# A change to a kernel

A Trainium2 kernel in Tile for eight cores. Each change is traced through the code before it is run; then its result is given, and at the end why.

## The inputs

From the reference program:

~~~python
D_MODEL = 2048
BATCH = 1
SEQ = 256
DEPTH = 1
PLE_DIM = 256
GDN_HEADS = 8
GDN_DK = 128
GDN_DV = 128
GDN_CONV = 4
GDN_CHUNK = 64
MOBA_HEADS = 8
MOBA_DH = 128
MOBA_BLOCK = 256
MOBA_TOPK = 3
MOBA_Q_BLOCK = 64
D_FF = -(-8 * D_MODEL // (3 * 256)) * 256
RMS_EPS = 1e-6
GDN_QK_W = GDN_HEADS * GDN_DK
GDN_V_W = GDN_HEADS * GDN_DV
MOBA_W = MOBA_HEADS * MOBA_DH
MIX_W = GDN_V_W + MOBA_W
IN_SPLITS = (GDN_QK_W, GDN_QK_W, GDN_V_W, GDN_V_W, GDN_HEADS, GDN_HEADS, MOBA_W, MOBA_W, MOBA_W)
IN_W = sum(IN_SPLITS)
CONV_W = 2 * GDN_QK_W + GDN_V_W
kernel_name = "hybrid_gdn_moba_parallel_heads"
_drawn_inputs = setup_float32
def setup_float32(seed: int = 0) -> dict:
    key = jax.random.key(0)
    ks = jax.random.split(key, 20)
    f32 = jnp.float32
    nrm = lambda k, shape, s: jax.random.normal(k, shape, f32) * s
    gain = lambda k, shape: 1.0 + 0.02 * jax.random.normal(k, shape, f32)
    dt = jnp.exp(jax.random.uniform(ks[6], (DEPTH, GDN_HEADS), f32, np.log(1e-3), np.log(1e-1)))
    return {
        "x": jax.random.normal(ks[0], (BATCH, SEQ, D_MODEL), f32),
        "p": jax.random.normal(ks[1], (DEPTH, BATCH, SEQ, PLE_DIM), f32),
        "attn_norm": gain(ks[2], (DEPTH, D_MODEL)),
        "w_in": nrm(ks[3], (DEPTH, D_MODEL, IN_W), D_MODEL ** -0.5),
        "conv_w": nrm(ks[4], (DEPTH, CONV_W, GDN_CONV), GDN_CONV ** -0.5),
        "A_log": jnp.log(jax.random.uniform(ks[5], (DEPTH, GDN_HEADS), f32, 1.0, 16.0)),
        "dt_bias": dt + jnp.log(-jnp.expm1(-dt)),
        "gdn_norm": gain(ks[7], (DEPTH, GDN_DV)),
        "q_norm": gain(ks[8], (DEPTH, MOBA_DH)),
        "k_norm": gain(ks[9], (DEPTH, MOBA_DH)),
        "w_o": nrm(ks[10], (DEPTH, MIX_W, D_MODEL), MIX_W ** -0.5),
        "ffn_norm": gain(ks[11], (DEPTH, D_MODEL)),
        "w_gate": nrm(ks[12], (DEPTH, D_MODEL, D_FF), D_MODEL ** -0.5),
        "w_up": nrm(ks[13], (DEPTH, D_MODEL, D_FF), D_MODEL ** -0.5),
        "w_down": nrm(ks[14], (DEPTH, D_FF, D_MODEL), D_FF ** -0.5),
        "ple_norm": gain(ks[15], (DEPTH, D_MODEL)),
        "w_ple_gate": nrm(ks[16], (DEPTH, D_MODEL, D_MODEL), D_MODEL ** -0.5),
        "w_ple_proj": nrm(ks[17], (DEPTH, PLE_DIM, D_MODEL), PLE_DIM ** -0.5),
    }
def setup_float32(seed=0):
    import zlib
    import numpy as np
    out = dict(_drawn_inputs(seed))
    spreads = {}
    factors = {'attn_norm': 4.014,
     'gdn_norm': 7.059,
     'q_norm': 8.0,
     'k_norm': 8.0,
     'ffn_norm': 12.793,
     'ple_norm': 200.0,
     'p': 8.0,
     'w_ple_gate': 8.0,
     'w_ple_proj': 8.0}
    for name, (base, spread) in spreads.items():
        noise = np.random.default_rng([zlib.crc32(name.encode()), seed]).standard_normal(out[name].shape)
        drawn = base * np.exp(spread * noise) if base else spread * noise
        out[name] = __import__('jax').numpy.asarray(drawn.astype(out[name].dtype))
    for name, factor in factors.items():
        out[name] = (out[name] * factor).astype(out[name].dtype)
    return out
def setup_inputs():
    return {k: jnp.asarray(v).astype(jnp.bfloat16) for k, v in setup_float32(0).items()}
~~~

## The kernel

This version passes the check below. Parts that the changes do not touch are left out, as marked.

~~~python
from concourse import mybir, bass
BF = mybir.dt.bfloat16
F16 = mybir.dt.float16
F32 = mybir.dt.float32
ACTF = mybir.ActivationFunctionType
ALU = mybir.AluOpType
AX = mybir.AxisListType
E8 = ("core_a", "core_b", "hbm")
GRP = [list(range(8))]
NEG = -1.0e30
def input_shard_spec():
    return {
        "A_log": (None, E8),
        "dt_bias": (None, E8),
        "w_o": (None, None, E8),
        "w_gate": (None, None, E8),
        "w_up": (None, None, E8),
        "w_down": (None, E8, None),
        "w_ple_gate": (None, None, E8),
        "w_ple_proj": (None, None, E8),
        "ffn_norm": (None, E8),
        "ple_norm": (None, E8),
    }
PACE = 6
ORDER = """
5 7 4 0 8 9 3 11 1 6 2 330 15 12 10 13 14 16 17 28 143 145 18 165 30 19 29 125 31 129 126 32 20 33 34 127 35 37 38 39 40 36 128 130 42 43 44 45 47 41
48 21 49 50 52 53 46 54 55 57 58 59 60 61 22 62 63 64 65 66 71 72 73 74 56 75 23 76 167 168 51 169 68 170 171 67 172 173 77 70 174 78 69 136 79 135
175 176 177 178 27 112 113 179 180 137 115 181 182 25 114 24 26 120 122 80 81 82 83 84 85 86 87 88 183 89 90 91 92 93 94 95 96 97 98 99 100 131 101
102 103 104 105 106 107 108 109 110 111 119 204 121 117 205 206 118 207 208 116 124 184 185 209 138 210 211 139 123 212 213 214 133 186 187 188 189
190 191 215 322 216 217 192 140 218 219 141 132 142 149 150 360 193 361 148 362 363 364 365 366 152 144 367 220 231 331 332 333 134 195 334 335 194
336 337 338 147 146 221 222 223 196 323 160 224 161 225 368 151 339 369 370 197 154 371 372 373 374 375 153 340 341 342 343 156 344 155 325 345 346
226 198 227 228 159 441 347 459 201 199 234 163 460 442 164 443 157 444 229 445 446 447 200 202 158 448 348 235 349 230 461 203 237 239 240 166 462
463 162 236 464 465 274 232 275 449 242 450 466 451 238 241 452 453 454 455 456 276 467 468 244 245 243 469 277 470 471 246 472 233 279 280 278 473
457 535 536 281 537 247 458 324 538 539 540 541 248 542 285 286 249 474 250 287 350 351 282 251 283 376 485 486 487 543 284 291 326 475 544 352 254
545 328 288 292 327 289 353 252 476 329 488 489 490 290 491 492 356 493 255 494 495 293 253 294 357 546 547 477 548 295 256 478 549 550 358 390 257
391 299 296 551 392 393 300 261 359 258 480 259 297 496 552 497 262 498 483 260 479 499 500 553 377 484 378 298 481 354 394 554 501 395 482 396 263
555 264 502 266 397 355 301 302 265 507 267 508 503 398 399 556 303 304 504 270 509 268 305 505 307 269 557 271 558 559 306 400 401 402 560 272 506
403 404 308 309 310 510 405 561 379 511 380 273 516 517 518 311 415 408 416 562 519 520 512 521 590 522 312 513 313 409 591 523 524 563 525 526 406
527 528 410 529 315 381 514 407 530 411 314 531 417 418 382 419 532 420 421 316 317 422 389 383 515 412 423 424 318 425 426 384 564 533 427 413 319
320 428 534 414 429 430 385 565 566 433 588 321 568 569 567 386 431 570 571 434 387 572 573 432 585 435 574 575 576 388 577 578 579 436 580 581 582
583 437 584 438 586 587 439 611 612 440 613 614 615 616 589 617 618 619 620 621 622 623 592 624 625 626 627 593 594 595 628 596 597 598 599 600 601
629 602 603 604 605 606 632 607 608 609 610 630 662 663 664 631 665 666 667 668 669 670 671 672 673 674 675 676 677 633 634 678 643 644 635 645 680
646 647 636 648 679 649 650 637 651 652 683 653 654 655 656 657 658 659 694 660 696 698 638 681 661 639 700 702 682 640 704 695 684 685 697 686 699
701 687 641 642 688 703 706 708 705 707 709 689 727 729 690 731 691 733 735 726 728 730 693 692 732 710 712 734 736 738 740 714 716 742 711 713 715
718 720 717 719 721 744 722 724 746 723 725 748 750 752 754 756 737 739 741 743 745 747 749 751 753 755 757
"""
BANKS = """
1 7 1 0 6 3 2 4 5 1 7 0 6 3 7 6 2 2 5 6 3 3 7 2 7 6 1 3 1 0 7 5 0 3 0 3 0 6 3 3 7 4 7 5 3 1 2 7 5 3 6 3 4 3 0 0 7 7 4 1 6 6 4 0 7 5 0 7 1 5 5 0 6 5 6
2 7 1 2 2 2 2 4 1 2 3 5 4 6 7 0 1 2 3
"""
ALT = """
113 116 118 120 135 146 147 148 201 233 236 246 251 260 265 269 287 290 295 311 321 457 475 482 484 501 506 532 534 564 567 587 610 641 660 661 679
692
"""
NW1 = 8
NW2 = 2
NW3 = 2
NWARM = 3
NW0 = 2
WG_ = (5, 7)
AG_ = (6,)
def kernel(tc, ins, outs):
    nc = tc.nc
    ops, alt, recording = [], {}, [True]
    class Rec:
        def __init__(self, key, eng):
            self.key, self.eng = key, eng
        def __getattr__(self, m):
            def f(*a, **k):
                ops.append((self.key, getattr(self.eng, m), a, k))
            return f
    V, S, P, T = Rec("V", nc.vector), Rec("S", nc.scalar), Rec("P", nc.gpsimd), Rec("T", nc.tensor)
    out = outs[0]
    x_d = ins["x"][0]
    win = ins["w_in"][0]
    pid = nc.sync.partition_id()
    pidp = nc.gpsimd.partition_id()
    with tc.sbuf_pool(name="sb", bufs=1) as sb:
        sa_cm = tc.sbuf_pool(name="sa", bufs=1)
        sa = sa_cm.__enter__()
        ps1_cm = tc.psum_pool(name="ps1", bufs=1)
        ps1 = ps1_cm.__enter__()
        banks = [ps1.tile([128, 512], F32, name=f"bank{i}") for i in range(8)]
        nbank = []
        bank_of = [int(w) for w in BANKS.split()]
        def bank(tag, n=512, dt=F32):
            nbank.append(tag)
            t = banks[bank_of[len(nbank) - 1]]
            return t[:, 0:n] if dt == F32 else t[:].bitcast(dt)[:, 0:n]
        def v3(ap, a):
            return ap.rearrange("p (a b) -> p a b", a=a)
        def dma(o, i):
            return nc.sync.dma_start(out=o, in_=i)
        xt = [sa.tile([128, 2048], BF, name=f"x{h}") for h in range(2)]
        arow = sa.tile([16, 128], BF, name="arow")
        w16 = sa.tile([128, 16, 16], BF, name="w16")
        alog = sa.tile([128, 2], BF, name="alog")
        convw = sa.tile([128, 3, 4], BF, name="convw")
        def load_in(name, base, parts=1):
            t = sa.tile([128, 16, 128], BF, name=name)
            n = 16 // parts
            for q in range(parts):
                dma(t[:, q * n:(q + 1) * n, :], win[q * n * 128:(q + 1) * n * 128, bass.ds(pid * 128 + base, 128)].rearrange("(k p) c -> p k c", p=128))
            return t
        dma(arow[:], ins["attn_norm"][0].rearrange("(k p) -> k p", p=128))
        for h in range(2):
            for c in range(2):
                dma(xt[h][:, c * 1024:(c + 1) * 1024], x_d[h * 128:(h + 1) * 128, c * 1024:(c + 1) * 1024])
        w_gk = load_in("w_gk", 1024, 2)
        with nc.allow_non_contiguous_dma(reason="small vectors"):
            dma(alog[:, 0:1], ins["A_log"][0:1, 0:1].to_broadcast([128, 1]))
            dma(alog[:, 1:2], ins["dt_bias"][0:1, 0:1].to_broadcast([128, 1]))
            dma(w16[:], win[:, 4096:4112].rearrange("(k p) c -> p k c", p=128))
            for i in range(3):
                dma(convw[:, i, :], ins["conv_w"][0][bass.ds(pid * 128 + 1024 * i, 128), :])
        w_gv = load_in("w_gv", 2048, 2)
        w_gq = load_in("w_gq", 0, 2)
        w_mk = load_in("w_mk", 5136, 2)
        w_mq = load_in("w_mq", 4112, 2)
        qkg = sb.tile([128, 2], BF, name="qkg")
        gdn_n = sb.tile([128, 1], BF, name="gdn_n")
        fnorm = sb.tile([128, 2], BF, name="fnorm")
        pnorm = sb.tile([128, 2], BF, name="pnorm")
        xown = sb.tile([128, 2, 256], BF, name="xown")
        with nc.allow_non_contiguous_dma(reason="small vectors"):
            dma(qkg[:, 0:1], ins["q_norm"][0].rearrange("(p o) -> p o", o=1))
            dma(qkg[:, 1:2], ins["k_norm"][0].rearrange("(p o) -> p o", o=1))
            dma(gdn_n[:], ins["gdn_norm"][0].rearrange("(p o) -> p o", o=1))
        w_gz = load_in("w_gz", 3072, 2)
        w_mv = load_in("w_mv", 6160, 4)
        with nc.allow_non_contiguous_dma(reason="small vectors"):
            dma(fnorm[:], ins["ffn_norm"][0].rearrange("(j p) -> p j", p=128))
            dma(pnorm[:], ins["ple_norm"][0].rearrange("(j p) -> p j", p=128))
        dma(xown[:], x_d[:, bass.ds(pid * 256, 256)].rearrange("(h p) c -> p h c", p=128))
        pace = []
        SYNC = mybir.DependencyInfo(mybir.DependencyClass.Sync, mybir.DependencyReason.DATA)
        def wdma(o, i, gates=()):
            d = nc.sync.dma_start(out=o, in_=i)
            for g in gates:
                tc.add_manual_dep(d.ins, g.name, SYNC, reason="let the exchange go first")
            if len(pace) >= PACE:
                tc.add_manual_dep(d.ins, pace[-PACE].ins.name, SYNC, reason="pace the weight stream")
            pace.append(d)
        w_o = sb.tile([128, 16, 256], BF, name="w_o")
        for q in range(2):
            wdma(w_o[:, q * 8:(q + 1) * 8, :], ins["w_o"][0][q * 1024:(q + 1) * 1024, :].rearrange("(k p) c -> p k c", p=128))
        wpp = sb.tile([128, 2, 256], BF, name="wpp")
        pt = sb.tile([128, 2, 256], BF, name="pt")
        CH = 352
        wg = [sb.tile([128, 16, CH], BF, name=f"wg{c}") for c in range(2)]
        wu = [sb.tile([128, 16, CH], BF, name=f"wu{c}") for c in range(2)]
        def ffn_load(c, a, b, gates=()):
            if c == 2:
                wdma(wpp[:], ins["w_ple_proj"][0].rearrange("(k p) c -> p k c", p=128), gates)
                wdma(pt[:], ins["p"][0, 0].rearrange("(h p) c -> p h c", p=128), gates)
                return
            n = (2, 4)[c]
            for i in range(a, b):
                kh = i // 2
                nm, t = (("w_gate", wg[c]), ("w_up", wu[c]))[i % 2]
                wdma(t[:, kh * n:(kh + 1) * n, :], ins[nm][0][kh * n * 128:(kh + 1) * n * 128, c * CH:(c + 1) * CH].rearrange("(k p) c -> p k c", p=128), gates if i - a < PACE else ())
        ffn_load(0, 0, 2)
        behind = {"o0": [(0, 2, 4)], "o1": [(0, 4, 5)], "h0": [(0, 5, 8)], "h1": [(0, 8, 16), (2, 0, 0), (1, 0, 8)]}
        ENG = mybir.EngineType
        def tile(shape, dt, name):
            return sa.tile(shape, dt, name=name)
        zb = tile([128, 512], BF, "zb")
        V.memset(zb[:], 0.0)
        mh = sb.tile([128, 16], F32, name="mh")
        V.memset(mh[:], -0.5)
        spd = sb.tile([128, 1], F32, name="spd")
        S.activation(out=spd[:], in_=mh[:, 0:1], func=ACTF.Softplus)
        ones32 = sb.tile([128, 128], F32, name="ones32")
        V.memset(ones32[:], 1.0)
        none16 = tile([128, 128], F16, "none16")
        V.memset(none16[:], -1.0)
        ones16 = tile([128, 128], F16, "ones16")
        V.memset(ones16[:], 1.0)
        oneb = tile([128, 128], BF, "oneb")
        V.memset(oneb[:], 1.0)
        raws = {}
        for nm in "kvq":
            raws[nm] = tile([128, 259], F16, f"raw{nm}")
            V.memset(raws[nm][:, 0:3], 0.0)
        idb = sb.tile([128, 128], BF, name="idb")
        id32 = sb.tile([128, 128], F32, name="id32")
        triu = tile([128, 128], F16, "triu")
        id16 = sb.tile([128, 128], F16, name="id16")
        id16x = sb.tile([128, 128], F16, name="id16x")
        mkLi = tile([128, 128], BF, "mkLi")
        mP = tile([128, 2, 128], F16, "mP")
        mOff = tile([128, 128], F16, "mOff")
        mInc = tile([128, 128], F16, "mInc")
        def sel(o, i, cmp, fill, step, cm, base=0, pat=None):
            P.affine_select(out=o, in_=i, pattern=pat or [[step, 128]], compare_op=cmp, fill=fill, base=base, channel_multiplier=cm)
        sel(idb[:], oneb[:], ALU.is_equal, 0.0, -1, 1)
        def warm(n):
            wm = bank("tp")
            for _ in range(n):
                T.matmul(wm, lhsT=zb[:, 0:128], rhs=zb[:], start=True, stop=True)
        warm(NWARM)
        sel(id32[:], ones32[:], ALU.is_equal, 0.0, -1, 1)
# ... lines 203 to 205 left out
        def f32of(t, n, name):
            o = sb.tile([128, n], F32, name=name)
            V.tensor_copy(o[:], t)
            return o
        def powm(o, i, n):
            P.tensor_tensor(out=o, in0=i, in1=mh[:, 0:n], op=ALU.pow)
        def rsq(o, ssq, n, inv, eps, name):
            t = sb.tile([128, n], F32, name=name)
            V.tensor_scalar(out=t[:], in0=ssq, scalar1=inv, scalar2=eps, op0=ALU.mult, op1=ALU.add)
            powm(o, t[:], n)
        def ts(eng, o, i, s1, s2=None, op0=ALU.mult, op1=ALU.mult):
            if s2 is None:
                eng.tensor_scalar(out=o, in0=i, scalar1=s1, scalar2=None, op0=op0)
                if recording and eng is V and op0 == ALU.mult:
                    alt[len(ops) - 1] = ("S", nc.scalar.activation, (), dict(out=o, in_=i, func=ACTF.Copy, scale=s1))
            else:
                eng.tensor_scalar(out=o, in0=i, scalar1=s1, scalar2=s2, op0=op0, op1=op1)
        def cp(eng, o, i):
            if eng is S:
                S.copy(out=o, in_=i)
            else:
                eng.tensor_copy(o, i)
            if recording:
                alt[len(ops) - 1] = ("V", nc.vector.tensor_copy, (o, i), {}) if eng is S else ("S", nc.scalar.copy, (), dict(out=o, in_=i))
        nscr = []
        def ssum(eng, o, i):
            nscr.append(tile([128, 128], BF, f"scr{len(nscr)}"))
            if eng is V:
                V.scalar_tensor_tensor(out=nscr[-1][:], in0=i, scalar=1.0, in1=i, op0=ALU.mult, op1=ALU.mult, accum_out=o)
            else:
                S.activation(out=nscr[-1][:], in_=i, func=ACTF.Square, accum_out=o)
        def mm(o, a, b, extra=None):
            T.matmul(o, lhsT=a, rhs=b, start=True, stop=extra is None)
            if extra is not None:
                T.matmul(o, lhsT=id16[:], rhs=extra, start=False, stop=True)
        E_ = (V, S)
# ... lines 242 to 255 left out
        def dgs(ci):
            for i in range(4 * ci, 4 * ci + 4):
                P.tensor_scalar(out=dg[:, i, :], in0=idb[:], scalar1=cwf[:, i:i + 1], scalar2=None, op0=ALU.mult)
# ... lines 259 to 261 left out
        alf = sb.tile([128, 2], F32, name="alf")
        P.tensor_copy(alf[:], alog[:])
        bap = bank("pj", 4)
        def ba_mm(h, a, b):
            for k in range(a, b):
                T.matmul(bap[:, 2 * h:2 * h + 2], lhsT=xnT[:, k, h * 128:(h + 1) * 128], rhs=wba[:, k, :], start=k == 0, stop=k == 15)
# ... lines 268 to 273 left out
        for g in range(8):
# ... lines 275 to 280 left out
            if g not in AG_:
                V.tensor_tensor(out=xnT[:, k0:k0 + 4, h * 128:(h + 1) * 128], in0=tp, in1=anf[:, k0:k0 + 4].unsqueeze(2).to_broadcast([128, 4, 128]), op=ALU.mult)
            else:
                for i in range(4):
                    S.activation(out=xnT[:, k0 + i, h * 128:(h + 1) * 128], in_=tp[:, i, :], func=ACTF.Copy, scale=anf[:, k0 + i:k0 + i + 1])
# ... lines 286 to 303 left out
        def sc_(eng, o, i, s1):
            S.activation(out=o, in_=i, func=ACTF.Copy, scale=s1)
            alt[len(ops) - 1] = ("V", nc.vector.tensor_scalar, (), dict(out=o, in0=i, scalar1=s1, scalar2=None, op0=ALU.mult))
        bc2 = lambda m: m.unsqueeze(1).to_broadcast([128, 2, 128])
        H = (slice(0, 128), slice(128, 256))
        def pch(w, both=False, h=0):
            pj = bank("pj", 256 if both else 128)
            for k in range(16):
                T.matmul(pj, lhsT=w[:, k, :], rhs=xnT[:, k, :] if both else xnT[:, k, H[h]], start=k == 0, stop=k == 15)
            return pj
        def ptok(w, h):
            pj = bank("pj", 128)
            for k in range(16):
                T.matmul(pj, lhsT=xnT[:, k, H[h]], rhs=w[:, k, :], start=k == 0, stop=k == 15)
            return pj
# ... lines 319 to 328 left out
        P.tensor_tensor(out=mOff[:], in0=lo[:], in1=mP[:, 0, :], op=ALU.subtract)
# ... lines 330 to 361 left out
        E12 = tile([128, 2, 2, 128], F16, "E12")
        for i, (op, sg) in enumerate(((ALU.max, -1.0), (ALU.min, 1.0))):
            for h in range(2):
                ts(V, d12[:, i, h, :], gBp[:, h, :], gc[:, h:h + 1], 0.0, op0=ALU.subtract, op1=op)
# ... lines 366 to 377 left out
        P.tensor_tensor(out=dM[:], in0=E12[:, 0], in1=bc2(mOff[:]), op=ALU.mult)
        sel(mInc[:], oneb[:], ALU.is_ge, 0.0, 1, -1)
        P.tensor_tensor(out=dQ[:], in0=E12[:, 1], in1=bc2(mInc[:]), op=ALU.mult)
        def conv_tok(w, nm, ci):
            pj = pch(w, both=True)
            V.tensor_tensor(out=raws[nm][:, 3:259], in0=pj, in1=rB[:], op=ALU.mult)
            cv = v3(bank("ch", 256), 2)
            for h in range(2):
                for j in range(4):
                    T.matmul(cv[:, h, :], lhsT=raws[nm][:, h * 128 + j:h * 128 + j + 128], rhs=dg[:, ci * 4 + j, :], start=j == 0, stop=j == 3)
            th = tile([128, 2, 128], F32, f"th{nm}")
            S.activation(out=th[:], in_=cv, func=ACTF.Tanh, scale=0.5)
            s2 = tile([128, 2, 128], F16, f"s2{nm}")
            V.scalar_tensor_tensor(out=s2[:], in0=th[:], scalar=1.0, in1=cv, op0=ALU.add, op1=ALU.mult)
            return s2
# ... lines 393 to 415 left out
        P.tensor_tensor(out=rkb1[:], in0=rk[:, 1:2], in1=beta[:, 1:2], op=ALU.mult)
        rkw = tile([128, 1], F32, "rkw")
        P.tensor_tensor(out=rkw[:], in0=rkb1[:], in1=egc1[:], op=ALU.mult)
        ts(V, B1[:, 128:256], s2k[:, 1, :], rkw[:])
        rkd = tile([128, 1], F32, "rkd")
        P.tensor_tensor(out=rkd[:], in0=rk[:, 0:1], in1=egd0[:], op=ALU.mult)
        kdec0 = tile([128, 128], F16, "kdec0")
        P.tensor_scalar(out=kdec0[:], in0=s2k[:, 0, :], scalar1=rkd[:], scalar2=None, op0=ALU.mult)
        Bs = (B0, B1)
        us = []
        def mm_add(h, o, ps, a, b):
            if h == 0:
                mm(ps, a, b)
                V.tensor_tensor(out=o, in0=ps, in1=b, op=ALU.add)
            else:
                mm(ps, a, b, b)
                cp(S, o, ps)
        for h in range(2):
            e = E_[h]
            G = v3(bank("ch", 256), 2)
            mm(G[:, 0, :], kT[:, h, 1, :], kT[:, h, 0, :])
            mm(G[:, 1, :], kT[:, h, 0, :], kT[:, h, 1, :])
            PP = tile([128, 2, 128], F16, f"P1_{h}")
            V.tensor_tensor(out=PP[:], in0=G, in1=dPP[:, h], op=ALU.mult)
            MO = tile([128, 128], F16, f"MO_{h}")
            V.tensor_tensor(out=MO[:], in0=G[:, 0, :], in1=dM[:, h, :], op=ALU.mult)
            Y = tile([128, 128], F16, f"Y1_{h}")
            P.tensor_tensor(out=Y[:], in0=PP[:, 1, :], in1=id16[:], op=ALU.add)
            for lev in range(3):
                np_ = 2 if lev < 2 else 1
                pp = v3(bank("ch", 128 * np_), np_)
                mm(pp[:, 0, :], PP[:, 1, :], PP[:, 0, :])
# ... lines 448 to 454 left out
                PP, Y = P2, Y2
# ... lines 456 to 459 left out
            N = tile([128, 2, 128], F16, f"N1_{h}")
# ... lines 461 to 463 left out
            X = tile([128, nb], F16, f"X0_{h}")
            cp(e, X[:], px)
            for lev in range(3):
                if lev < 2:
                    npl = 2 if lev == 0 else 1
                    pn = v3(bank("ch", 128 * npl), npl)
                    if npl == 2:
# ... lines 471 to 475 left out
                X2 = tile([128, nb], F16, f"X{lev + 1}_{h}")
                mm_add(h, X2[:], px, N[:, 0 if lev == 2 else 1, :], X[:])
                N, X = N2, X2
            us.append(X)
# ... lines 480 to 496 left out
        P.tensor_tensor(out=gqk[:], in0=qkgf[:, 0:1], in1=qkgf[:, 1:2], op=ALU.mult)
        gnf = tile([128, 1], F32, "gnf")
        P.tensor_copy(gnf[:], gdn_n[:])
        gnh = sb.tile([128, 1], F32, name="gnh")
        ts(P, gnh[:], gnf[:], 0.5)
        ones16b = sb.tile([128, 1], BF, name="onesb")
        V.memset(ones16b[:], 1.0)
        def tok_ssq(src, name):
            s_ = tile([128, 128], BF, f"tsq{name}")
            S.activation(out=s_[:], in_=src, func=ACTF.Square)
            p = bank("ch", 1)
            T.matmul(p, lhsT=s_[:], rhs=ones16b[:], start=True, stop=True)
            return p
# ... lines 510 to 530 left out
        P.tensor_tensor(out=qd1[:], in0=qT[:, 1, :], in1=eB[:], op=ALU.mult)
        zgs, oss = [], []
        osend = [sb.tile([128, 2, 128], F16, name=f"osend{h}") for h in range(2)]
        og = [sb.tile([128, 8, 2, 128], F16, name=f"og{h}") for h in range(2)]
        for h in range(2):
# ... lines 536 to 541 left out
            if h == 0:
                T.matmul(po, lhsT=qk[:, 0, :], rhs=u0[:], start=True, stop=True)
            else:
                T.matmul(po, lhsT=qd1[:], rhs=S1[:], start=True, stop=False)
                T.matmul(po, lhsT=qk[:, 1, :], rhs=u1[:], start=False, stop=True)
# ... lines 547 to 557 left out
        SC = 128 ** -0.5
# ... lines 559 to 578 left out
        for h in range(2):
# ... lines 580 to 603 left out
            pn = tile([128, 256], F16, f"pn{h}")
            ts(V, pn[:, 0:nk], pr[:, 0:nk], rs[:])
            tpp = v3(bank("ch", nk, F16), h + 1)
            for kk in range(h + 1):
                T.transpose(tpp[:, kk, :], pn[:, kk * 128:(kk + 1) * 128], id16[:])
            pT = tile([128, 2, 128], F16, f"pT{h}")
            cp(S, pT[:, 0:h + 1, :], tpp)
            pv = ptok(w_mv, h)
            if h == 0:
                ts(V, mv[:, 0, :], pv, rx[:, 0:1])
            else:
                sc_(S, mv[:, 1, :], pv, rx[:, 1:2])
            po = bank("ch", 128)
            for kk in range(h + 1):
                T.matmul(po, lhsT=mv[:, kk, :], rhs=pT[:, kk, :], start=kk == 0, stop=kk == h)
            cp(E_[h], osend[h][:, 1, :], po)
        def xchg(dst, src, stream, a2a, small=False):
            with tc.collective(replica_groups=GRP, shared_outs=[dst], sems=1, stream=stream) as cc:
                (recv,) = cc.sems
                if a2a:
                    inc = cc.remote_dma_broadcast_einops(dst, src, remote_sem=recv, rearrange="R p S f -> S p R f")
                else:
                    inc = cc.remote_dma_broadcast_einops(dst, src, remote_sem=recv, repeat="R p f -> S p R f")
                cc.wait_inc(recv, inc, acquire=[dst])
        def exchange(dst, src, stream, a2a=False, small=False):
            if emitted:
                xchg(dst, src, stream, a2a)
            else:
                ops.append(("X", xchg, (dst, src, stream, a2a, small), {}))
                wr[len(ops) - 1] = [i for i in range(len(ops) - 1) if ops[i][0] != "X" and out_of(ops[i]) == src.tensor.name]
        def out_of(o):
            w = o[3]["out"] if "out" in o[3] else o[2][0]
            return w.tensor.name
        wr = {}
        emitted = []
        def tile2(shape, dt, name):
            return sb.tile(shape, dt, name=name)
        bk = bank
        for h in range(2):
            exchange(og[h][:].rearrange("p r t c -> p r (t c)"), osend[h][:].rearrange("p t c -> p (t c)"), f"o{h}")
        fnf = tile2([128, 2], F32, "fnf")
        ts(V, fnf[:], fnorm[:], 1.0 / 16)
        pnf = tile2([128, 2], F32, "pnf")
        ts(V, pnf[:], pnorm[:], 1.0 / 1024)
        ptT = tile2([128, 2, 2, 128], BF, "ptT")
        pp05 = tile2([128, 2, 256], F32, "pp05")
        h1 = tile2([128, 2, 2, 128], F32, "h1")
        hss = [tile2([128, 2], F16, f"hss{h}") for h in range(2)]
        hsg = [tile2([128, 8, 2], F16, f"hsg{h}") for h in range(2)]
        hs_ = [tile2([128, 256], F16, f"hsend{h}") for h in range(2)]
        hg = [tile2([128, 8, 256], F16, f"hg{h}") for h in range(2)]
        sqt = [tile2([128, 2, 128], BF, f"sqt{h}") for h in range(2)]
        def ssq_out(psrc, dst, q):
            for j in range(2):
                S.activation(out=q[:, j, :], in_=psrc(j), func=ACTF.Square)
            pss = bk("pd", 1)
            for j in range(2):
                T.matmul(pss, lhsT=q[:, j, :], rhs=ones16b[:], start=j == 0, stop=j == 1)
            hl = dst.bitcast(BF)
            V.tensor_copy(hl[:, 0:1], pss)
            V.tensor_tensor(out=hl[:, 1:2], in0=pss, in1=hl[:, 0:1], op=ALU.subtract)
        def rnorm(src, scale, name):
            ss = tile2([128, 1], F32, f"nss{name}")
            V.reduce_sum(out=ss[:], in_=src.bitcast(BF), axis=AX.XY)
            t = tile2([128, 1], F32, f"nrt{name}")
            ts(V, t[:], ss[:], 1.0 / 2048, 1e-6, op1=ALU.add)
            r = tile2([128, 1], F32, f"nr{name}")
            powm(r[:], t[:], 1)
            rs = tile2([128, 2], F32, f"nrs{name}")
            ts(V, rs[:, 0:1], r[:], 0.5 * scale)
            ts(V, rs[:, 1:2], r[:], r[:], 0.5 * scale * scale / 16.0)
            return rs
        pgu = {}
        def gu(c, h, k0, k1):
            if k0 == 0:
                pgu[c, h] = (bk("pg", CH), bk("pu", CH))
            pg, pu = pgu[c, h]
            for k in range(k0, k1):
                lhs = hg[h][:, k // 2, (k % 2) * 128:(k % 2 + 1) * 128]
                T.matmul(pg, lhsT=lhs, rhs=wg[c][:, k, :], start=k == 0, stop=k == 15)
                T.matmul(pu, lhsT=lhs, rhs=wu[c][:, k, :], start=k == 0, stop=k == 15)
        rf = []
        for h in range(2):
            for j in range(2):
                pw = bank("ch", 128)
                for t in range(2):
                    for r in range(8):
                        T.matmul(pw, lhsT=w_o[:, t * 8 + r, j * 128:(j + 1) * 128], rhs=og[h][:, r, t, :], start=t == 0 and r == 0, stop=False)
                T.matmul(pw, lhsT=xown[:, h, j * 128:(j + 1) * 128], rhs=idb[:], start=False, stop=True)
                if j == 0:
                    sc_(S, hs_[h][:, 0:128], pw, fnf[:, 0:1])
                    cp(V, h1[:, h, 0, :], pw)
                else:
                    ts(V, hs_[h][:, 128:256], pw, fnf[:, 1:2])
                    cp(S, h1[:, h, 1, :], pw)
            exchange(hg[h][:], hs_[h][:], f"h{h}")
            ssq_out(lambda j: h1[:, h, j, :], hss[h][:], sqt[h])
            exchange(hsg[h][:], hss[h][:], f"o{h}", small=True)
            rf.append(rnorm(hsg[h][:], 16.0, f"f{h}"))
        for h in range(2):
            gu(0, h, 0, 16)
        order = [int(w) for w in ORDER.split()]
        for w in ALT.split():
            ops[int(w)] = alt[int(w)]
        ENGS = {ENG.PE, ENG.Activation, ENG.DVE}
        ms2_cm = tc.manual_schedule(engines=ENGS | {ENG.Pool})
        ms2_cm.__enter__()
        done = {}
        for i in order:
            key, f, a, k = ops[i]
            if key == "X" and not emitted:
                emitted.append(True)
                ms2_cm.__exit__(None, None, None)
                ms2_cm = tc.manual_schedule(engines=ENGS | {ENG.SP})
                ms2_cm.__enter__()
            done[i] = f(*a, **k)
            if key == "X" and not a[4]:
                for piece in behind[a[2]]:
                    ffn_load(*piece, gates=[done[j].ins for j in wr[i]])
        recording.clear()
        V, S, P, T = nc.vector, nc.scalar, nc.gpsimd, nc.tensor
        E_ = (V, S)
        sa_cm.__exit__(None, None, None)
        sc_cm = tc.sbuf_pool(name="sc", bufs=1, reuse_waits="tile")
        sc = sc_cm.__enter__()
        wd = [sc.tile([128, 3, 2048], BF, name=f"wd{c}") for c in range(2)]
        wpg = sc.tile([128, 16, 256], BF, name="wpg")
        def tile2(shape, dt, name):
            return sc.tile(shape, dt, name=name)
        turn = {}
        def bk(tag, n=512, dt=F32):
            i = turn[tag] = turn.get(tag, -1) + 1
            t = banks[{"pg": (0, 2), "pu": (1, 3), "tp": (4, 5), "pd": (6, 7)}[tag][i % 2]]
            return t[:, 0:n] if dt == F32 else t[:].bitcast(dt)[:, 0:n]
        def warm2(n):
            if n:
                wm = bk("tp")
                for _ in range(n):
                    T.matmul(wm, lhsT=w_o[:, 0, 0:128], rhs=w_o[:, 0:2, :].rearrange("p a b -> p (a b)"), start=True, stop=True)
        actT = [tile2([128, 6, 128], F16, f"actT{h}") for h in range(2)]
        acs = {}
        def act(c, h):
            pg, pu = pgu[c, h]
            tg = tile2([128, CH], F32, f"tg{h}{c}")
            S.activation(out=tg[:], in_=pg, func=ACTF.Tanh, scale=rf[h][:, 0:1])
            a1 = tile2([128, CH], F32, f"a1{h}{c}")
            V.scalar_tensor_tensor(out=a1[:], in0=tg[:], scalar=1.0, in1=pg, op0=ALU.add, op1=ALU.mult)
            ac = tile2([128, CH], F16, f"ac{h}{c}")
            V.scalar_tensor_tensor(out=ac[:], in0=a1[:], scalar=rf[h][:, 1:2], in1=pu, op0=ALU.mult, op1=ALU.mult)
            acs[c, h] = ac
        def actr(c, h):
            ac = acs[c, h]
            tp = v3(bk("tp", 384, F16), 3)
            for i, n in enumerate((128, 128, 96)):
                T.transpose(tp[0:n, i, :], ac[:, i * 128:i * 128 + n], id16[:])
            V.tensor_copy(actT[h][:, c * 3:c * 3 + 2, :], tp[:, 0:2, :])
            S.copy(out=actT[h][0:96, c * 3 + 2, :], in_=tp[0:96, 2, :])
        for c in range(2):
            for q in range(2):
                wdma(wd[c][:, q, :], ins["w_down"][0][c * CH + q * 128:c * CH + (q + 1) * 128, :])
            wdma(wd[c][0:96, 2, :], ins["w_down"][0][c * CH + 256:c * CH + 352, :])
        for q in range(2):
            wdma(wpg[:, q * 8:(q + 1) * 8, :], ins["w_ple_gate"][0][q * 1024:(q + 1) * 1024, :].rearrange("(k p) c -> p k c", p=128))
        act(0, 0)
        act(0, 1)
        tpps = []
        for h in range(2):
            tpps.append(v3(bk("tp", 256, BF), 2))
            for k in range(2):
                T.transpose(tpps[h][:, k, :], pt[:, h, k * 128:(k + 1) * 128], idb[:])
            V.tensor_copy(ptT[:, h], tpps[h])
        gu(1, 0, 0, 3)
        actr(0, 0)
        for h in range(2):
            ppj = bk("pd", 256)
            for k in range(2):
                T.matmul(ppj, lhsT=ptT[:, h, k, :], rhs=wpp[:, k, :], start=k == 0, stop=k == 1)
            S.activation(out=pp05[:, h, :], in_=ppj, func=ACTF.Copy, scale=0.5)
        gu(1, 0, 3, 9)
        actr(0, 1)
        gu(1, 0, 9, 16)
        act(1, 0)
        gu(1, 1, 0, 7)
        actr(1, 0)
        gu(1, 1, 7, 16)
        act(1, 1)
        part0 = tile2([128, 8, 256], F16, "part0")
        recv0 = tile2([128, 8, 256], F16, "recv0")
        part1 = [tile2([128, 8, 128], F16, f"part1{j}") for j in range(2)]
        recv1 = [tile2([128, 8, 128], F16, f"recv1{j}") for j in range(2)]
        hs2 = [[tile2([128, 128], F16, f"hsb{h}{j}") for j in range(2)] for h in range(2)]
        hs2f = tile2([128, 256], F16, "hsbf")
        hg20 = tile2([128, 8, 256], F16, "hgb0")
        hg21 = [tile2([128, 8, 128], F16, f"hgb1{j}") for j in range(2)]
        hs2s = [tile2([128, 2], F16, f"hsbs{h}") for h in range(2)]
        hg2s = [tile2([128, 8, 2], F16, f"hgbs{h}") for h in range(2)]
        h2p = [tile2([128, 256], F32, f"h2p{h}") for h in range(2)]
        h2t = [tile2([128, 2, 128], F32, f"h2_{h}") for h in range(2)]
        sqk = [tile2([128, 2, 128], BF, f"sqk{h}") for h in range(2)]
        fin = [tile2([128, 8, 256], BF, f"fin{h}") for h in range(2)]
        h1p = tile2([128, 2, 2, 128], F32, "h1p")
        for j in range(2):
            P.tensor_scalar(out=h1p[:, :, j, :], in0=h1[:, :, j, :], scalar1=pnf[:, j:j + 1], scalar2=None, op0=ALU.mult)
        def down0(q):
            pd = bk("pd", 512)
            for i in range(6):
                n = 96 if i % 3 == 2 else 128
                T.matmul(pd, lhsT=actT[0][0:n, i, :], rhs=wd[i // 3][0:n, i % 3, q * 512:(q + 1) * 512], start=i == 0, stop=i == 5)
            cp(V if q % 2 == 0 else S, part0[:, 2 * q:2 * q + 2, :].rearrange("p a b -> p (a b)"), pd)
        def down1(j, s0, ns, e, tag, mid=None):
            pd = bk(tag, ns * 128)
            for i in range(6):
                if i == 4 and mid:
                    mid()
                n = 96 if i % 3 == 2 else 128
                w = wd[i // 3][0:n, i % 3, :].rearrange("p (s j c) -> p j s c", s=8, j=2)[:, j, s0:s0 + ns, :]
                T.matmul(v3(pd, ns), lhsT=actT[1][0:n, i, :], rhs=w, start=i == 0, stop=i == 5)
            cp(e, part1[j][:, s0:s0 + ns, :], v3(pd, ns))
        def h2out(h, j, ph, dst):
            V.scalar_tensor_tensor(out=dst, in0=ph, scalar=pnf[:, j:j + 1], in1=h1p[:, h, j, :], op0=ALU.mult, op1=ALU.add)
        def h2res(h, j, ph):
            V.tensor_tensor(out=h2t[h][:, j, :], in0=ph, in1=h1[:, h, j, :], op=ALU.add)
        def h2tok(h):
            pt2 = bk("tp", 256)
            for j in range(2):
                T.matmul(pt2[:, j * 128:(j + 1) * 128], lhsT=h2t[h][:, j, :], rhs=id32[:], start=True, stop=True)
            V.tensor_tensor(out=h2p[h][:], in0=pt2, in1=pp05[:, h, :], op=ALU.add)
        def ssq_sq(h, js=(0, 1)):
            for j in js:
                S.activation(out=sqk[h][:, j, :], in_=h2t[h][:, j, :], func=ACTF.Square)
        def ssq_mm(h):
            pss = bk("tp", 1)
            for j in range(2):
                T.matmul(pss, lhsT=sqk[h][:, j, :], rhs=ones16b[:], start=j == 0, stop=j == 1)
            return pss
        def ssq_x(h, pss):
            hl = hs2s[h][:].bitcast(BF)
            V.tensor_copy(hl[:, 0:1], pss)
            V.tensor_tensor(out=hl[:, 1:2], in0=pss, in1=hl[:, 0:1], op=ALU.subtract)
            exchange(hg2s[h][:], hs2s[h][:], f"gs{h}")
        def rn_a(h):
            ss = tile2([128, 1], F32, f"nssp{h}")
            V.reduce_sum(out=ss[:], in_=hg2s[h][:].bitcast(BF), axis=AX.XY)
            t = tile2([128, 1], F32, f"nrtp{h}")
            ts(V, t[:], ss[:], 1.0 / 2048, 1e-6, op1=ALU.add)
            r = tile2([128, 1], F32, f"nrp{h}")
            powm(r[:], t[:], 1)
            return r
        def rn_b(h, r):
            rs = tile2([128, 1], F32, f"nrsp{h}")
            ts(V, rs[:], r[:], 512.0)
            return rs
        def out_half(h, pg, rp):
            tg = tile2([128, 256], F32, f"tgp{h}")
            S.activation(out=tg[:], in_=pg, func=ACTF.Tanh, scale=rp[:, 0:1])
            m = tile2([128, 256], F32, f"mp{h}")
            V.tensor_tensor(out=m[:], in0=tg[:], in1=pp05[:, h, :], op=ALU.mult)
            ob = tile2([128, 256], BF, f"ob{h}")
            V.tensor_tensor(out=ob[:], in0=m[:], in1=h2p[h][:], op=ALU.add)
            return ob
        def out_send(h, ob):
            for i in range(2 if h else 1):
                a, b = (64 * i, 64 * i + 64) if h else (0, 128)
                exchange(fin[h][a:b], ob[a:b, :], f"f{h}{i}")
            for i in range(2 if h else 1):
                a, b = (64 * i, 64 * i + 64) if h else (0, 128)
                nc.sync.dma_start(out=out[0, h * 128 + a:h * 128 + b, :], in_=fin[h][a:b].rearrange("p r c -> p (r c)"))
        def h2sum1(j):
            ph = bk("pg" if j == 0 else "pu", 128)
            for r in range(8):
                T.matmul(ph, lhsT=recv1[j][:, r, :], rhs=id16x[:], start=r == 0, stop=r == 7)
            if j == 0:
                h2out(1, j, ph, hs2[1][j][:])
                h2res(1, j, ph)
            else:
                h2res(1, j, ph)
                h2out(1, j, ph, hs2[1][j][:])
            exchange(hg21[j][:], hs2[1][j][:], f"g1{j}")
        down0(0)
        down0(1)
        actr(1, 1)
        down0(2)
        down0(3)
        exchange(recv0[:], part0[:], "d0", a2a=True)
        down1(0, 0, 4, V, "pd")
        down1(0, 4, 4, S, "pd")
        exchange(recv1[0][:], part1[0][:], "d10", a2a=True)
        s4 = tile2([128, 4, 256], F16, "s4")
        V.tensor_tensor(out=s4[:], in0=recv0[:, 0:4, :], in1=recv0[:, 4:8, :], op=ALU.add)
        s2_ = tile2([128, 2, 256], F16, "s2_")
        V.tensor_tensor(out=s2_[:], in0=s4[:, 0:2, :], in1=s4[:, 2:4, :], op=ALU.add)
        s1_ = tile2([128, 256], F16, "s1_")
        V.tensor_tensor(out=s1_[:], in0=s2_[:, 0, :], in1=s2_[:, 1, :], op=ALU.add)
        ph0 = [bk("pg", 128), bk("pu", 128)]
        down1(1, 0, 4, S, "pd", mid=lambda: [T.matmul(ph0[j], lhsT=s1_[:, j * 128:(j + 1) * 128], rhs=id16x[:], start=True, stop=True) for j in range(2)])
        for j in range(2):
            h2out(0, j, ph0[j], hs2f[:, j * 128:(j + 1) * 128])
        exchange(hg20[:], hs2f[:], "g0")
        for j in range(2):
            h2res(0, j, ph0[j])
        ssq_sq(0)
        down1(1, 4, 2, V, "pd")
        down1(1, 6, 2, S, "tp")
        exchange(recv1[1][:], part1[1][:], "d11", a2a=True)
        h2sum1(0)
        pss = ssq_mm(0)
        ssq_sq(1, (0,))
        ssq_x(0, pss)
        h2tok(0)
        r0 = rn_a(0)
        pgp = [bk("pd", 256), bk("pd", 256)]
        def ple0(a, b):
            for k in range(a, b):
                T.matmul(pgp[0], lhsT=hg20[:, k // 2, (k % 2) * 128:(k % 2 + 1) * 128], rhs=wpg[:, k, :], start=k == 0, stop=k == 15)
        def ple1(j):
            for r in range(8):
                T.matmul(pgp[1], lhsT=hg21[j][:, r, :], rhs=wpg[:, 2 * r + j, :], start=j == 0 and r == 0, stop=j == 1 and r == 7)
        ple0(0, 5)
        h2sum1(1)
        rp0 = rn_b(0, r0)
        ssq_sq(1, (1,))
        ple0(5, 11)
        pss = ssq_mm(1)
        ssq_x(1, pss)
        ple0(11, 16)
        ple1(0)
        ple1(1)
        ob0 = out_half(0, pgp[0], rp0)
        r1 = rn_a(1)
        out_send(0, ob0)
        rp1 = rn_b(1, r1)
        h2tok(1)
        out_send(1, out_half(1, pgp[1], rp1))
        ms2_cm.__exit__(None, None, None)
        sc_cm.__exit__(None, None, None)
        ps1_cm.__exit__(None, None, None)
~~~

## The check

Each version is built for the chip and then run in the instruction-level simulator with its race detector on. The run must end, and the outputs must be finite and agree with the reference within bounds. A version can fail by a data race, a semaphore race, a deadlock, NaN or inf, wrong values, a read of memory that it has not written, or a refusal by the build. The simulator fills memory that was never written with NaN and refuses most reads of bytes that still belong to an earlier tile. Tile gives a tile its slot at its first write; tiles of one tag take their slots in the order in which the code first writes them, while other ready work may be reordered; a deadlock over slots is found when the kernel is built. The race detector takes semaphore waits and drains, with what follows from them, as order. Queue order serves between TensorE's matmuls and transposes, except in the row-tile case below; on another engine it does not order a compute instruction's write after an earlier compute instruction's read, whatever the distance. It also counts as data races, when nothing orders them, two engines on one PSUM bank and 32-partition quadrant, reads included; two matmuls from different row tiles of one tiling mode into one bank and quadrant; and two Pool instructions in which different Q7 cores both read or both write the same 16 partitions, the cores being counted from each operand's start partition. A wait on an engine's compute instruction covers its earlier compute instructions. Most reads of SBUF or PSUM bytes last written under another tensor's name are refused, padding included.

## Change 1, to the kernel above

~~~diff
--- before.py
+++ after.py
@@ -1,4 +1,6 @@
 from concourse import mybir, bass
+from concourse.libnrt import PhysicalAddress
+from concourse.replica_groups import get_dma_mask_from_physical, logical_to_physical_core_id
 BF = mybir.dt.bfloat16
 F16 = mybir.dt.float16
 F32 = mybir.dt.float32
@@ -862,11 +864,20 @@
             V.tensor_tensor(out=ob[:], in0=m[:], in1=h2p[h][:], op=ALU.add)
             return ob
         def out_send(h, ob):
-            for i in range(2 if h else 1):
-                a, b = (64 * i, 64 * i + 64) if h else (0, 128)
-                exchange(fin[h][a:b], ob[a:b, :], f"f{h}{i}")
-            for i in range(2 if h else 1):
-                a, b = (64 * i, 64 * i + 64) if h else (0, 128)
+            parts = [(0, 128)] if h == 0 else [(0, 64), (64, 128)]
+            for i, (a, b) in enumerate(parts):
+                with tc.collective(replica_groups=GRP, shared_outs=[fin[h][a:b]], sems=1, stream=f"f{h}{i}") as cc:
+                    (recv,) = cc.sems
+                    for arm in tc.SwitchCoreId([mybir.EngineType.Pool]):
+                        me = arm.logical % 8
+                        first = arm.logical - me
+                        phys = [logical_to_physical_core_id(first + r, arm.node_id_4) for r in range(8)]
+                        to = PhysicalAddress.from_phys(phys[0], node_id=arm.node_id_4)
+                        cc.remote_dma(fin[h][a:b, me, :], ob[a:b, :], remote_sem=recv, pid=to.pnc, routing_id=to.rid,
+                                      dma_engine_mask=get_dma_mask_from_physical(phys[me], phys[0]))
+                        if me == 0:
+                            inc = sum(get_dma_mask_from_physical(p, phys[0]).bit_count() for p in phys)
+                            cc.wait_inc(recv, inc, acquire=[fin[h][a:b]])
                 nc.sync.dma_start(out=out[0, h * 128 + a:h * 128 + b, :], in_=fin[h][a:b].rearrange("p r c -> p (r c)"))
         def h2sum1(j):
             ph = bk("pg" if j == 0 else "pu", 128)
~~~

### Trace

1. The diff, hunk by hunk.
 - Hunk 1 imports `PhysicalAddress`, `get_dma_mask_from_physical` and `logical_to_physical_core_id`. It touches no buffer.
 - Hunk 2 rewrites `out_send`. The part bounds are unchanged: (0,128) for h=0, and (0,64), (64,128) for h=1. The call `exchange(fin[h][a:b], ob[a:b, :], ...)` becomes an open `tc.collective` with one semaphore `recv`, a Pool `SwitchCoreId`, one `cc.remote_dma` per core and one `cc.wait_inc` under `if me == 0`.
 - The store `nc.sync.dma_start(out=out[0, ...], in_=fin[h][a:b]...)` stays, but moves into the same loop. Touched: `fin`, `ob`, `out`, `recv`, streams `f00`, `f10`, `f11`. No PSUM bank changes.

2. Shapes of the new transfer. `fin[h]` is [128, 8, 256] BF and `ob` is [128, 256] BF. For h=0, me=0 the destination is `fin[0][0:128, 0, :]` and the source `ob[0:128, :]`, both [128, 256]. For me=3 the slot is 3; for me=7 it is 7, the last of eight. For h=1 the parts are 64 partitions, 512 bytes each. The dtypes are equal, so there is no cast. DMA between SBUFs is legal, and no PSUM operand appears. Bounds hold.

3. Does core 0 get every slot? On each arm `me = arm.logical % 8` and `first = arm.logical - me`, so logical core 0 gives me=0 and first=0, and logical core 7 gives me=7 and first=0. Each arm sends to `phys[0]`, into slot `me`. Eight senders write eight disjoint slots of core 0's `fin[h][a:b]`, 8 x 256 = 2048 columns, in the order that the old broadcast's `R p f -> S p R f` gave. Core 0's contents are complete.

4. Is core 0's semaphore count right? Each sender passes `dma_engine_mask=get_dma_mask_from_physical(phys[me], phys[0])`. The waiter adds `get_dma_mask_from_physical(p, phys[0]).bit_count()` over the same eight cores. If each selected engine posts one increment, the sum equals the full count. The Trainium skill's DMA page says that each participating engine's last descriptor posts a strongly ordered +1 and that only the full count means all data landed. The sum waits for all masks, its own send included, so it is a full count and not a partial one. How the helper turns a mask into increments is not printed. The count is consistent on the printed lines.

5. Can the three collectives mix increments? Each opens its own `sems=1` and its own stream: `f00`, `f10`, `f11`. The wait for `f10` can be met only by `f10`'s `recv`. On cores 1 to 7 `recv` receives no remote increment, and no arm there waits on it. No core waits for something that is not sent, so a hang from a missing increment does not appear.

6. Source side. `ob` is written by `V.tensor_tensor(out=ob[:], ...)` before `out_send` runs, and Tile tracks that write for the remote DMA's read. `ob0` and `ob1` are separately named tiles, so no slot is rewritten under a send in flight. That suspicion closes on the `f"ob{h}"` name.

7. Order of the h=1 parts. Formerly both exchanges came before both stores; now exchange 0, store 0, exchange 1, store 1. The first store reads `fin[1][0:64]`, the second collective writes `fin[1][64:128]`. The ranges are disjoint, so the reordering creates no overlap.

8. Who writes `fin` on the other cores? The store is outside the `SwitchCoreId` loop and has no test on `me`, so it is traced for every core: `nc.sync.dma_start(out=out[0, h * 128 + a:...], in_=fin[h][a:b].rearrange("p r c -> p (r c)"))`.
 - Core 0: `fin[0]` slots 0 to 7 arrive, then `wait_inc` with `acquire=[fin[h][a:b]]`, then the store. Good.
 - Core 3: it sends `ob` to core 0's slot 3. Nothing is sent to core 3, because `to` is built from `phys[0]` on every arm. It does not even write its own slot 3 locally.
 - Core 7: the same.
 
 Before the change, the `repeat="R p f -> S p R f"` broadcast filled `fin` on every core, and each core waited on `recv`.

9. Is there another writer of `fin` that closes this? The printed uses of `fin` are its creation, `fin = [tile2([128, 8, 256], BF, f"fin{h}") for h in range(2)]`, and `out_send`. No memset or copy names it, and the left-out lines end before the `sc` pool opens, so they cannot write it. On cores 1 to 7 all 2 x 4096 bytes per partition of `fin` are therefore unwritten under that name at every store.

10. What do those bytes hold? `sc` opens after `sa_cm.__exit__`, with `reuse_waits="tile"`, so its tiles may take space that `sa` tiles held. Where `fin` lands cannot be formed from the printed lines, since parts of `sa` are left out.
 - If it overlaps old `sa` bytes, the store reads bytes last written under another tensor's name, which the check refuses.
 - If it lies in fresh space, the store reads memory that was never written, NaN-filled.
 
 `shared_outs` declares `fin` to the scheduler; it moves no data to cores 1 to 7.

11. Could the bad stores be harmless? That would need cores 1 to 7's `out` to be ignored by the check and the read of unwritten bytes to go unflagged. The printed lines store a full `out` on every core and do not say which copy is compared. The gather to core 0 alone would make sense only under such a rule, so some chance of passing remains.

12. Weighing. Core 0's path, with slots, count and acquire, holds together. On seven cores the unconditioned store reads a tile that nothing wrote, and this does not depend on the schedule. It is first met at h=0's store, as a read of unwritten or foreign bytes. A builder refusal of a wait inside one arm is possible but unsupported by the printed lines. The forecast is a failure by reading unwritten memory, with NaN as the nearest alternative.

Verdict before the run: it reads memory that it has not written, or goes out of bounds (chance of passing: 33 in 100).

### Result

The version read memory that it had not written, or went out of bounds.

~~~text
concourse.bass_interp.WorkerFailure: Worker process crashed during simulation: 2 (exit code 1), 4 (exit code 1), 6 (exit code 1), 7 (exit code 1), 8 (exit code 1)
Worker 2 raised RuntimeError: Attempt to read data for sbuf tensor fin0_1340 (id: 266) accessed memory that's potentially conflicting with
- P2_1_271 (line 168, id: 125)
- Y2_1_272 (line 168, id: 126)
~~~

## Trying a fix

Steps 8 to 10 found it. Worker 2's message names `fin0_1340` (id 266), which `out_send` stores although only core 0 receives it; `P2_1_271` and `Y2_1_272` are its space's earlier tenants. The store, for both `h`, must run only on the receiving core.

~~~diff
--- before.py
+++ after.py
@@ -879,5 +879,7 @@
                             inc = sum(get_dma_mask_from_physical(p, phys[0]).bit_count() for p in phys)
                             cc.wait_inc(recv, inc, acquire=[fin[h][a:b]])
-                nc.sync.dma_start(out=out[0, h * 128 + a:h * 128 + b, :], in_=fin[h][a:b].rearrange("p r c -> p (r c)"))
+                for arm in tc.SwitchCoreId([mybir.EngineType.Pool]):
+                    if arm.logical % 8 == 0:
+                        nc.gpsimd.dma_start(out=out[0, h * 128 + a:h * 128 + b, :], in_=fin[h][a:b].rearrange("p r c -> p (r c)"))
         def h2sum1(j):
             ph = bk("pg" if j == 0 else "pu", 128)
~~~

Only logical core 0 now reads `fin`, after the join, where the store waits for the full count, so the foreign bytes are never read. The Pool queue issues the store because the printed switch covers Pool. The main risk is that cores 1 to 7 leave `out` unwritten, which fails if their copies are compared. An empty arm could also be refused, or core 0's count could prove wrong. A pass is somewhat more likely than not. Chance of passing: 62 in 100.

The patched version passed the check.

The patched version passed; it was not run on a chip. The run confirms that core 0's slots and count serve the store, and that a switch with empty arms is accepted. The patch cures the fault. It gives up the stores of seven cores, whose `out` stays unwritten; that the check ignores those copies is likely. It also moves the store from the SP queue to Pool, which no run tested as needed. No other printed line reads `fin`.

## Why change 1 failed

Most reads of SBUF or PSUM bytes last written under another tensor's name are refused, this store's among them: that rule comes from the check. A count announced in one arm makes later reads and writes of the buffers in `acquire=` wait, but brings no data to the other cores. Before the change `repeat="R p f -> S p R f"` filled `fin` on every core, so the same store was safe.

On a chip (not run) the failing version would, by the code, store stale bytes into seven cores' `out`; whether anyone uses those copies is not printed.

The trace in hindsight. The forecast was right, by the right cause. Steps 8 and 9 decided it, and both hold.

Step 4 rested on an unprinted helper; the patched version's pass supports its count. Step 5 did not see that the store after the join waits for the padded count. Step 10 left the placement of `fin` open; the message settles it for `fin0`, over old `sa` tiles. Step 11's doubt is settled in part: the read is flagged, and the patched version passes with `out` stored on core 0 alone. Step 12's builder refusal did not occur.

To carry over. When a broadcast to all cores becomes a send to one core, check every later read of the destination that all cores still run, and find who writes those bytes on each of the others.
